# A change to a kernel

A Trainium2 kernel in raw Bass. Each change is traced through the code before it is run; then its result is given, and at the end why.

## The inputs

From the reference program:

~~~python
D_MODEL = 2048
BATCH = 1
SEQ = 256
DEPTH = 1
DEC_BATCH = 8
DEC_SEQ = 1
PAST_LEN = 1024
PAGE_SIZE = 128
EPS = 1e-6
NEG_INF = -1e30
F32 = jnp.float32
POOL_WINDOWS = (2, 4, 8, 16)
POOL_GROUP = D_MODEL // 8
POOL_WIDTH = POOL_GROUP * len(POOL_WINDOWS)
POOL_HIST = max(POOL_WINDOWS) - 1
DIL_CONFIGS = ((128, 1), (512, 4), (2048, 16))
N_DIL = len(DIL_CONFIGS)
DIL_HEAD_DIM = 128
DIL_HEADS = D_MODEL // 256
DIL_WIDTH = DIL_HEADS * DIL_HEAD_DIM
DIL_BLOCK = 128
GLA_HEADS = 4
GLA_KEY_WIDTH = D_MODEL // 2
GLA_VAL_WIDTH = D_MODEL
GLA_DK = GLA_KEY_WIDTH // GLA_HEADS
GLA_DV = GLA_VAL_WIDTH // GLA_HEADS
GLA_RANK = 16
GLA_TAU = 16.0
GLA_CHUNK = 64
N_BRANCH = 3
COL_SIZES = (POOL_WIDTH,) + (DIL_WIDTH,) * (3 * N_DIL) + (GLA_KEY_WIDTH, GLA_KEY_WIDTH, GLA_VAL_WIDTH, GLA_VAL_WIDTH, GLA_RANK, N_BRANCH * D_MODEL)
N_IN = sum(COL_SIZES)
REL_BUCKETS = 32
REL_MAX_DIST = 2048
N_REL_HEADS = N_DIL * DIL_HEADS
MEM_LEN = 256
X_HEADS = 4
D_FF = 11 * D_MODEL // 4
~~~

The reference program's inputs, by name, type and shape:

~~~text
x_prompt: float32 [1, 256, 2048]
x_sample: float32 [8, 1, 2048]
state_pool: float32 [1, 8, 15, 1024]
cache_dil1_kv: float32 [1, 8, 128, 2, 8, 128]
cache_dil2_kv: float32 [1, 8, 512, 2, 8, 128]
cache_dil3_kv: float32 [1, 8, 1024, 2, 8, 128]
state_gla: float32 [1, 8, 4, 256, 512]
cache_mem_kv: float32 [1, 8, 256, 2, 4, 256]
state_ffn_conv: float32 [1, 8, 2, 11264]
mem_prompt: float32 [1, 256, 2048]
rel_bias: float32 [32, 24]
norm_mix_pre: float32 [1, 2048]
norm_mix_post: float32 [1, 2048]
w_in: float32 [1, 2048, 22544]
pool_w: float32 [1, 4, 256, 256]
pool_scale: float32 [1, 1024]
gla_w_a2: float32 [1, 16, 1024]
gla_b_a: float32 [1, 1024]
gla_norm: float32 [1, 2048]
w_br_pool: float32 [1, 1024, 2048]
w_br_dil: float32 [1, 1024, 2048]
w_br_gla: float32 [1, 2048, 2048]
w_mix_out: float32 [1, 2048, 2048]
norm_x_pre: float32 [1, 2048]
norm_x_post: float32 [1, 2048]
norm_mem: float32 [1, 2048]
w_xq: float32 [1, 2048, 1024]
w_xkv: float32 [1, 2048, 2048]
w_xo: float32 [1, 1024, 2048]
norm_ffn_pre: float32 [1, 2048]
norm_ffn_post: float32 [1, 2048]
w_up: float32 [1, 2048, 11264]
conv_w: float32 [1, 3, 11264]
conv_b: float32 [1, 11264]
w_down: float32 [1, 5632, 2048]
~~~

## The kernel

This version passes the check below. Parts that the changes do not touch are left out, as marked.

~~~python
from contextlib import ExitStack
import numpy as np
import concourse.bass as bass
from concourse import mybir
from concourse.alu_op_type import AluOpType as ALU
F32 = mybir.dt.float32
F32R = mybir.dt.float32r
ACT = mybir.ActivationFunctionType
AX = mybir.AxisListType
ds = bass.ds
P = 128
D = 2048
NP = 256
NS = 8
T = NP + NS
# ... lines 16 to 29 left out
DSLOTS = (128, 128, 64)
CACHE = (128, 512, 1024)
SSEEN = sum(DSLOTS)
H = 8
E = 128
# ... lines 35 to 38 left out
PC_MIXPRE, PC_MIXPOST, PC_XPRE, PC_XPOST, PC_MEM, PC_FPRE, PC_FPOST = range(0, 112, 16)
PC_PSCALE, PC_BA, PC_GNORM, PC_CW, PC_CB = 112, 120, 128, 144, 408
# ... lines 41 to 51 left out
    def at(self, name, body=0):
        return self.sem, body * self.n + (self.n + self.names.index(name) + 1)
class Phase:
    def __init__(self, book, slots, outs, bodies):
        self.c0, self.slots, self.outs = book["c"], slots, outs
# ... lines 57 to 60 left out
        self.evac = book["evac"]
# ... lines 62 to 73 left out
    def before(self, b, i=0):
        return self.evac[b], i * self.outs.count(b) + (self.base[b] + 1)
def build(nc, A):
    with ExitStack() as ctx:
# ... lines 78 to 85 left out
        def at(name, shape, off, dt=F32):
            return nc.alloc_sbuf_tensor_at(name, shape, dtype=dt, offset=off, align_bytes=8)
        TB = T * 4
        W_RAW, W_HI, W_LO = (region(RING * SLOT * 4) for _ in range(3))
        R_HH, R_HL = (region(KB * TB) for _ in range(2))
        R_YH, R_YL = (region(FH * TB) for _ in range(2))
        R_M = region(KB * TB)
        R_X = region(KB * TB)
        R_CONST = region(512 * 2 + 2048)
        R_Z = region(21984)
# ... lines 96 to 105 left out
        ident = at("identity", [P, P], R_CONST)
# ... lines 107 to 109 left out
        onehot = at("onehot", [33, 3 * 383 + SSEEN + 3], R_Z + 2560)
# ... lines 111 to 149 left out
        vcache = at("v_cache", [P, 3, NS, E], R_X)
        s1 = at("scores_late", [P, 3, NP], R_X + 12288)
        s0 = at("scores_early", [P, 3, P], R_X + 15360)
        yt3, yt4 = R_YH + 8 * TB, R_YL + 8 * TB
        kcache = at("k_cache", [P, NS, E], yt3)
# ... lines 155 to 176 stand in the diff
        UW, UP, US = 400, 15, 272
        u_ctx = at("pool_context", [P, 4, UW], R_X)
        wsum = [at(f"pool_window_sums{n}", [P, 2, UW], R_X + 6400 + 3200 * n) for n in range(2)]
# ... lines 180 to 222 left out
            return (sqr, cg, cv)[t % 9 // 3][:, t % 3, :]
        bank = [ctx.enter_context(nc.psum_tensor(f"bank{b}", [P, 512], F32)) for b in range(8)]
        d_toep = nc.dram_tensor("scratch_bias", [3, 8, 384], F32, kind="Internal").ap()
# ... lines 226 to 232 stand in the diff
        slot_loaded = [sem(f"slot{r}_loaded") for r in range(RING)]
        hi_ready = sem("weights_hi_ready")
        lo_ready = sem("weights_lo_ready")
        projected = sem("slots_projected")
        evac = [sem(f"bank{b}_emptied") for b in range(3)]
        book = {"c": 0, "bank": {0: 0, 1: 0, 2: 0}, "evac": evac}
# ... lines 239 to 250 left out
        for kind, n in DB_SLOTS:
# ... lines 252 to 276 left out
        def steps(name, names):
            counted.append(Steps(sem(name), names))
            return counted[-1]
        A_SET = steps("scalar_setup", "sq0 sq2 root sx0 sx2 " + " ".join(f"hi{t}" for t in range(KB)))
        V_SET = steps("vector_setup", "sq1 var rstd sx1 par tz0 tz1 tz2 sb " + " ".join(f"lo{t}" for t in range(KB)) + " sel")
        P_SET = steps("tensor_setup", "par tz0 tz1 tz2 sb " + " ".join(f"x{t}" for t in range(KB)))
        G_SET = steps("gpsimd_setup", "ident0 ident ones neg stat keep1 keep apart rows0")
        A_PRE = steps("scalar_gate", "abs0 exp0 ln0 abs1 exp1 ln1 ea")
        DEC = [slice(0, 2), slice(2, 8)]
        V_PRE = steps("vector_gate", " ".join(f"z{t}" for t in range(8)) + " " + " ".join(
            f"min{n} scale{n} " + " ".join(f"scan{t}" for t in range(d.start, d.stop)) for n, d in enumerate(DEC)))
# ... lines 288 to 295 left out
        A_GT = steps("scalar_gla_tail", " ".join(f"sd{b}_{t}" for b in range(NS) for t in range(2))
                     + " om0 om1 om2 om3 os sq root yh0 yh1 yh2 yh3")
        V_GT = steps("vector_gla_tail", "qm " + " ".join(f"sn{b}_{t}" for b in range(NS) for t in range(2))
                     + " var rstd on osr yl0 yl1 yl2 yl3")
        P_GT = steps("tensor_gla_tail", " ".join(f"os{b}" for b in range(NS)) + " ot ssq")
        A_DIL = steps("scalar_dil", "kv0 kv1 e1 e0")
        V_DIL = steps("vector_dil", "b1_0 b0_0 qk0 b1_1 b0_1 m0 sc0 b1_2 b0_2 qk1 mx1 mx0 rc n1 n0")
# ... lines 303 to 309 stand in the diff
        V_DB = steps("vector_dil_branch", " ".join(f"add{n}" for n in range(KB)))
        A_PO = steps("scalar_pool", "h0 d0 h1 d1 h2 d2 h3 d3 " + " ".join(f"y{t}" for t in range(8)))
# ... lines 312 to 320 left out
        A_MH = steps("scalar_merged", "m0 m1 m2 m3")
        V_MH = steps("vector_merged", "m0 m1 m2 m3 zero")
# ... lines 323 to 368 left out
        A_X = steps("scalar_x", x_names({"qs": "qt", "sm": "se", "ps": "ps", "po": "om0 om1 om2 om3", "pv": "xo",
# ... lines 370 to 400 left out
        dq_st = sem("dil_q_stored")
        bs_in = sem("bias_sample_loaded")
        k_in = sem("k_cache_loaded")
        k2_in = sem("k_cache_third_group_loaded")
        v_in = sem("v_cache_loaded")
        qb_in = sem("q_spread_loaded")
        kv_st = [sem(f"kv{g}_stored") for g in range(3)]
        qs_st = [sem(f"qkv_sample{g}_stored") for g in range(3)]
# ... lines 409 to 438 left out
        def load(sp, p, j, i, parts):
            sp.wait_ge(lo_ready, p.c(j, i) * 2 + 2)
            r = p.s(j)
            for b0, nb, width, src in parts:
                sp.dma_start(raw[:, r, b0 * P:b0 * P + nb * width].rearrange("p (k n) -> p k n", n=width),
                             src.rearrange("(k p) n -> p k n", p=P)).then_inc(slot_loaded[r], 16)
# ... lines 445 to 468 left out
        def turn(out, in_, rows):
            return nc.tensor.transpose(out, in_, ident[0:rows, 0:rows])
# ... lines 471 to 475 left out
        def wait_loop(pool, *waits):
            for s, value in waits:
                pool.wait_ge(s, value)
            pool.sem_inc(gpsimd_turns, 1)
        def wait_here(sp, *waits):
            for s, value in waits:
# ... lines 482 to 487 stand in the diff
        mem_cache = A["cache_mem_kv"][0].rearrange("b (m p) v h e -> v h p b m e", p=P)
        block = ctx.enter_context(nc.Block())
        @block.sync
        def _(sp):
# ... lines 492 to 511 left out
                return [(0, 8, 2 * P, w[:, ds(i * 2 * P, 2 * P)])]
            def k_load(h, g):
                wait_here(sp, V_DT.at("sc2", h - 1) if g == 0 else V_DIL.at("sc0", h))
# ... lines 515 to 524 stand in the diff
            def dil_loads(h, first):
                for j in range(9):
                    if not first:
                        if j == 2:
                            k_load(h - 1, 1)
                        if j == 3:
                            v_load(h - 1)
                    if j == 5:
                        if first:
                            sp.wait_ge(bt_made, 48)
                            sp.wait_ge(projected, PH_DIL.c(0))
                        bias_load(h)
                    load(sp, PH_DIL, j, h, w_cols(h * E + (COL_DIL + 3 * DIL_W * (j // 3) + DIL_W * (j % 3))))
# ... lines 538 to 552 left out
                    load(sp, p_e, q, 0, pair_src(w, 6 + q))
            def dil_last(j):
                if j == 1:
                    k_load(7, 1)
                if j == 2:
                    v_load(7)
            for j in range(DR):
                load(sp, PH_DIL_G, j, 0, gate_src(1, j))
                dil_last(j)
            for j, (kind, n) in enumerate(DB_SLOTS):
                load(sp, PH_DIL_B, j, 0, pair_src(A["w_br_dil"][0], n) if kind == "pair" else gate_src(1, n))
            sp.wait_ge(*G_DT.at("st2", 7))
            sp.wait_ge(*P_DT.at("pvs", 7))
# ... lines 566 to 628 left out
        def _(pool):
# ... lines 630 to 643 left out
            nc.gpsimd.memset(g_qm[:, :, :, :], 0.0).then_inc(G_SET("apart"), 1)
# ... lines 645 to 647 left out
            pool.wait_ge(*V_SET.at("sb"))
            pool.dma_start(d_sbias[:, 0:SSEEN + 3], sbias_all[:, 0:SSEEN + 3]).then_inc(bias_stored, 16)
# ... lines 650 to 679 left out
            def v_spread(h, q):
# ... lines 681 to 683 left out
                else:
                    wait_loop(pool, V_GT.at(f"sn{2 * q - 3}_1", h))
                rows = d_vs[ds(h, 1), 2 * q:2 * q + 2, :].rearrange("a b v -> a (b v)")
                pool.dma_start(g_vb[:, 2 * r:2 * r + 2, :].rearrange("p b v -> p (b v)"),
                               rows.to_broadcast([P, 1024])).then_inc(vb_in[r], 16)
            def gla_tail(h):
                for q in range(4):
                    wait_loop(pool, V_GT.at(f"sn{2 * q + 1}_1", h))
# ... lines 692 to 702 left out
            for q in range(3):
                pool.wait_ge(ss_out[q], state_count(3 if q == 0 else q, 3))
            pool.wait_ge(S_stored, 4 * 16)
# ... lines 706 to 717 stand in the diff
                    if g or m:
# ... lines 719 to 726 stand in the diff
            def dil_body(h):
                dil_group(h, 0, G_DIL("st0"))
# ... lines 729 to 735 stand in the diff
            with pool.Fori(1, 8) as h:
                dil_tail(h - 1)
                dil_body(h)
            dil_tail(7)
            pool.wait_ge(*P_DT.at("pvs", 7))
# ... lines 741 to 753 left out
            def key_rows(n):
                pool.wait_ge(*V_KV.at(f"t{4 * n + 3}"))
                cols = slice(n * 512, n * 512 + 512)
# ... lines 757 to 793 left out
        def _(act):
# ... lines 795 to 797 left out
            for name, r0 in groups:
                src = A[name].rearrange("l (t p) -> (l t) p", p=P)
                act.dma_start(prow[r0:r0 + src.shape[0], 0, :], src).then_inc(par_loaded, 16)
# ... lines 801 to 828 left out
            for t in range(KB):
                act.wait_ge(*P_SET.at(f"x{t}"))
                nc.scalar.activation(h_hi[:, t, :], bank[3 + t % 5][:, 0:T], ACT.Copy,
                                     scale=param(PC_MIXPRE, t)).then_inc(A_SET(f"hi{t}"), 1)
# ... lines 833 to 907 left out
            def gla_tail(k, h):
                if k < 5:
                    for b in TAIL_SEQS[k]:
                        act.wait_ge(ss_in[b // 2 % 3], state_count(b // 2, h))
                        for t in range(2):
                            st = pair_state(b)[:, t, :]
                            nc.scalar.activation(st, st, ACT.Copy, scale=la[:, ds(h * 2 + t, 1), NP + b])\
                                .then_inc(A_GT(f"sd{b}_{t}"), 1)
                if k == 5:
                    act.wait_ge(*P_GT.at("os7", h))
                    for c in range(4):
                        rows = slice(32 * c, 32 * c + NS)
# ... lines 920 to 930 left out
                if k == 8:
# ... lines 932 to 934 left out
                    for v in range(4):
                        nc.scalar.activation(y_hi[:, ds(h * 4 + v, 1), :], g_o[:, v:v + 1, :], ACT.Copy,
                                             scale=param(PC_GNORM, h * 4 + v)).then_inc(A_GT(f"yh{v}"), 1)
# ... lines 938 to 940 left out
            for j in range(GR):
# ... lines 942 to 945 left out
                nc.scalar.activation(gates[j][:, 0, :], bank[p.outs[j]][:, 0:T], ACT.Sigmoid).then_inc(evac[p.outs[j]], 1)
# ... lines 947 to 949 left out
            for j, (kind, n) in enumerate(GB_SLOTS):
                act.wait_ge(projected, p.c(j) + 1)
                if kind == "gate":
                    act.wait_ge(*p.saved(GB_SLOTS.index(("branch", n - GR))))
                    nc.scalar.activation(gates[n - GR][:, 0, :], bank[p.outs[j]][:, 0:T], ACT.Sigmoid)\
                        .then_inc(evac[p.outs[j]], 1)
                split_hi(act, p, j)
            def copy(out, in_):
                return nc.scalar.activation(out, in_, ACT.Copy)
            def dil_body(h, tail, first=False):
                p = PH_DIL
                for j in range(9):
                    g = j // 3
                    act.wait_ge(projected, p.c(j, h) + 1)
# ... lines 964 to 970 stand in the diff
                        g = (3, 8).index(j)
                        act.wait_ge(*P_DIL.at(f"kv{g}", h))
                        act.wait_ge(*G_DIL.at(f"st{g}", h - 1))
                        act.wait_ge(*P_DT.at("pv", h - 1))
                        copy(kvtok[:, g, :, :, :].rearrange("p v m e -> p (v m e)"), bank[6][:, :])\
                            .then_inc(A_DIL(f"kv{g}"), 1)
                    if j == 8:
                        for n, (sc, st, mx) in enumerate(((s1, 0, "mx1"), (s0, 1, "mx0"))):
                            act.wait_ge(*V_DIL.at(mx, h))
                            flat = sc[:, :, :].rearrange("p g k -> p (g k)")
                            nc.scalar.activation(flat, flat, ACT.Exp, bias=dst[:, st:st + 1],
                                                 accum_out=dst[:, 2 + st:3 + st]).then_inc(A_DIL(("e1", "e0")[n]), 1)
            def dil_tail(k, h):
                if k == 0:
                    act.wait_ge(*P_DT.at("kv2", h))
                    act.wait_ge(*G_DT.at("st2", h - 1))
                    copy(kvtok[:, 2, :, :, :].rearrange("p v m e -> p (v m e)"), bank[6][:, :])\
                        .then_inc(A_DT("kv2"), 1)
                if k == 1:
                    for g in (0, 2):
                        act.wait_ge(*P_DT.at(f"pt{g}", h))
                        copy(pT[:, g, :], bank[3 + g][:, 0:384]).then_inc(A_DT(f"pt{g}"), 1)
                if k == 2:
                    act.wait_ge(*P_DT.at("pv", h))
                    copy(y_hi[:, ds(h, 1), 0:NP], bank[7][:, None, 0:NP]).then_inc(A_DT("yh"), 1)
# ... lines 996 to 1001 stand in the diff
                                         accum_out=dss[:, 1:2]).then_inc(A_DT("se"), 1)
                if k == 6:
# ... lines 1004 to 1010 stand in the diff
                        rows = slice(32 * c, 32 * c + NS)
                        copy(dom[rows, :], bank[3][rows, 0:E]).then_inc(A_DT(f"om{c}"), 1)
                if k == 8:
                    act.wait_ge(*P_DT.at("pvs", h))
                    copy(y_hi[:, ds(h, 1), NP:T], bank[3][:, None, E:E + NS]).then_inc(A_DT("yhs"), 1)
# ... lines 1016 to 1019 left out
            def pair_gates(p_g, p_b, p_e, ring, tail, early=None):
                for j in range(4):
                    act.wait_ge(projected, p_g.c(j) + 1)
                    nc.scalar.activation(ring[:, j, :], bank[p_g.outs[j]][:, 0:T], ACT.Sigmoid)\
                        .then_inc(evac[p_g.outs[j]], 1)
# ... lines 1025 to 1028 left out
                with act.Fori(0, 3) as i:
                    for j in range(6):
                        act.wait_ge(projected, p_b.c(j, i) + 1)
                        if j % 3:
# ... lines 1033 to 1035 left out
                            nc.scalar.activation(ring[:, 2 * q + r, :], bank[p_b.outs[k]][:, 0:T], ACT.Sigmoid)\
                                .then_inc(evac[p_b.outs[k]], 1)
# ... lines 1038 to 1043 left out
            def dil_gate(p, j, k, n):
                act.wait_ge(projected, p.c(j) + 1)
                if n == 4:
                    act.wait_ge(*P_DT.at("qs2", 7))
                if n >= DR:
                    act.wait_ge(*p.saved(DB_OUT["pair", (n - DR) // 2, (n - DR) % 2]))
                nc.scalar.activation(gates_d[n % DR][:, :], bank[p.outs[k]][:, 0:T], ACT.Sigmoid).then_inc(evac[p.outs[k]], 1)
# ... lines 1051 to 1058 left out
            for j in range(8):
# ... lines 1060 to 1068 left out
                copy(u[:, US + 15:US + 16 * NS:16], ps[:, NP:T]).then_inc(evac[PH_PU.outs[j]], 1)
                split_hi(act, PH_PU, j)
                if j % 2:
# ... lines 1072 to 1076 left out
                    copy(y_hi[:, 8 + 2 * g:10 + 2 * g, :], pdiff[:, :, :]).then_inc(A_PO(f"d{g}"), 1)
            def pool_scaled(k):
                if k != 4:
                    return
                for t in range(8):
# ... lines 1082 to 1085 left out
                    nc.scalar.activation(y_hi[:, t, :], bank[PH_PW.outs[t]][:, 0:T], ACT.Copy,
                                         scale=param(PC_PSCALE, t)).then_inc(A_PO(f"y{t}"), 1)
# ... lines 1088 to 1171 left out
            def x_piece(w, h):
# ... lines 1173 to 1190 left out
                if w == "sm":
# ... lines 1192 to 1194 left out
                    nc.scalar.activation(ssx[:, :], bank[7][0:NS, 0:NP], ACT.Exp, scale=1.0 / 16, bias=xss[:, 1:2],
                                         accum_out=xss[:, 2:3]).then_inc(A_X(f"se_{h}"), 1)
# ... lines 1197 to 1317 left out
        def _(pe):
# ... lines 1319 to 1359 left out
            def gla_head(h, tail):
                p = PH_GLA
                for j in range(12):
# ... lines 1363 to 1399 left out
                    def inter(name):
                        for v in range(4):
                            for t in range(2):
                                mm = nc.tensor.matmul(bank[5][:, v * P:v * P + P], g_S[:, t, v * P:v * P + P],
                                                      g_qt[:, t, P:NP], start=False, stop=v == 3 and t == 1,
                                                      skip_group_check=True)
# ... lines 1406 to 1422 left out
            def gla_tail(k, h):
                if 1 <= k < 6:
                    for b in TAIL_SEQS[k - 1]:
                        pe.wait_ge(*V_GT.at(f"sn{b}_1", h))
# ... lines 1427 to 1460 left out
            def y_ready(n):
                return V_GT.at("yl3", 2) if n < 12 else V_GT.at(f"yl{n - 12}", 3)
# ... lines 1463 to 1465 left out
            def dil_scores(h, g):
                p = PH_DIL
                pe.wait_ge(*p.saved(3 * g + 1, h))
                if g == 0:
                    pe.wait_ge(*A_DT.at("pt2", h - 1))
                    pe.wait_ge(*V_DT.at("pt1", h - 1))
                else:
                    pe.wait_ge(*V_DIL.at(f"b0_{g - 1}", h))
                q, k = qkvT[:, 3 * g, :], qkvT[:, 3 * g + 1, :]
# ... lines 1475 to 1478 left out
            def dil_turn(h, g, st):
                pe.wait_ge(*PH_DIL.saved(3 * g + 2, h))
                pe.wait_ge(*(A_DT.at("kv2", h - 1) if g == 0 else A_DIL.at(f"kv{g - 1}", h)))
                for v in range(2):
                    for m in range(2):
                        mm = turn(bank[6][:, (2 * v + m) * P:(2 * v + m + 1) * P],
# ... lines 1485 to 1493 stand in the diff
                    if j == 5:
                        pe.wait_ge(*V_DIL.at("qk0", h))
# ... lines 1496 to 1500 left out
            def dil_tail(k, h, last=False):
                if k == 0:
                    dil_turn(h, 2, P_DT)
                if k == 1:
                    pe.wait_ge(*V_DIL.at("n0", h))
                    pe.wait_ge(*V_DT.at("yls", h - 1))
                    for g in range(3):
                        for n, src in enumerate((s0[:, g, :], s1[:, g, 0:P], s1[:, g, P:NP])):
                            mm = turn(bank[3 + g][:, n * P:n * P + P], src, P)
                        mm.then_inc(P_DT(f"pt{g}"), 1)
                if k == 2:
                    pe.wait_ge(*A_DT.at("kv2", h))
                    pe.wait_ge(*V_DT.at("qk2", h))
                    pe.wait_ge(*A_DT.at("pt2", h))
                    pe.wait_ge(*V_DT.at("pt1", h))
                    for g in range(3):
                        nc.tensor.matmul(bank[7][:, 0:NP], kvtok[:, g, 1, 0, :], pT[:, g, 0:NP], start=g == 0, stop=False,
                                         skip_group_check=True)
                        mm = nc.tensor.matmul(bank[7][:, P:NP], kvtok[:, g, 1, 1, :], pT[:, g, NP:384], start=False,
                                              stop=g == 2, skip_group_check=True)
                    mm.then_inc(P_DT("pv"), 1)
# ... lines 1522 to 1545 stand in the diff
                                                  start=g == 0 and b < 4, stop=g == 2 and b >= 4)
# ... lines 1547 to 1557 stand in the diff
                dil_body(h, lambda k: dil_tail(k, h - 1))
            def pair_products(p_g, p_b, p_e, x_hi, x_lo, tail, ready):
                for j in range(4):
# ... lines 1561 to 1579 left out
            for j, (kind, n) in enumerate(DB_SLOTS):
                for r in range(2 if kind == "pair" else 1):
                    mm = product(pe, PH_DIL_B, j, DB_OUT[kind, n, r], 0,
                                 over(y_hi, y_lo, 8, r * P, 0, 2 * P) if kind == "pair" else H_BLOCKS, fresh=r == 0,
                                 each=(lambda b: V_DT.at("yls", 6 + b // 7)) if j + r == 0 else None)
                mm.then_inc(projected, 1)
            def new_rows(g):
# ... lines 1587 to 1590 left out
                for t in range(2):
                    u = u_ctx[:, 2 * (g % 2) + t, :]
                    turn(out[0:15, t * P:t * P + P], u[:, UP + NP - 15:UP + NP], P)
                    mm = turn(out[0:NS, NP + t * P:NP + t * P + P], u[:, US + 15:US + 16 * NS:16], P)
# ... lines 1595 to 1657 left out
            def kv_turn(n):
# ... lines 1659 to 1661 left out
                src = kT[n // 4][:, n % 4, :] if n < 8 else kvr[:, n % 2, :]
# ... lines 1663 to 1867 left out
        def _(dve):
# ... lines 1869 to 1885 left out
            nc.vector.tensor_copy(sbias_all[:, 0:SSEEN + 3], bank[6][0:8, 0:SSEEN + 3]).then_inc(V_SET("sb"), 1)
# ... lines 1887 to 1923 left out
            def gla_head(h, tail):
                p = PH_GLA
                for j in range(12):
# ... lines 1927 to 1976 left out
                    if j == 10:
                        dve.wait_ge(*P_GLA.at("u1", h))
                        dve.wait_ge(*V_GLA.at("S0_1", h))
                        for t in range(2):
                            nc.vector.scalar_tensor_tensor(
                                out=g_S[:, t, :], in0=g_S[:, t, :], scalar=g_dec[:, t, 3:4], in1=bank[6 + t][:, :],
                                op0=ALU.mult, op1=ALU.add).then_inc(V_GLA(f"S1_{t}"), 1)
            def gla_tail(k, h):
# ... lines 1985 to 1989 left out
                if k < 5:
                    for b in TAIL_SEQS[k]:
                        dve.wait_ge(vb_in[b // 2 % 2], h * 32 + (b // 4 * 16 + 16))
                        dve.wait_ge(*A_GT.at(f"sd{b}_1", h))
                        for t in range(2):
                            st = pair_state(b)[:, t, :]
                            nc.vector.scalar_tensor_tensor(out=st, in0=g_vb[:, b % 4, :],
                                                           scalar=g_ks[:, ds(h * 2 + t, 1), b], in1=st,
                                                           op0=ALU.mult, op1=ALU.add).then_inc(V_GT(f"sn{b}_{t}"), 1)
                if k == 7:
# ... lines 2000 to 2005 left out
                    nc.vector.tensor_tensor(g_o[:, :, :], g_o[:, :, :], g_rstd[:, None, :].to_broadcast([P, 4, T]),
# ... lines 2007 to 2009 left out
                if k == 8:
                    dve.wait_ge(*V_GT.at("osr", h))
                    for v in range(4):
                        dve.wait_ge(*A_GT.at(f"yh{v}", h))
                        row = ds(h * 4 + v, 1)
                        nc.vector.scalar_tensor_tensor(out=y_lo[:, row, :], in0=g_o[:, v:v + 1, :],
                                                       scalar=param(PC_GNORM, h * 4 + v),
                                                       in1=y_hi[:, row, :].bitcast(F32),
                                                       op0=ALU.mult, op1=ALU.subtract).then_inc(V_GT(f"yl{v}"), 1)
# ... lines 2019 to 2028 left out
            for j, (kind, n) in enumerate(GB_SLOTS):
                dve.wait_ge(projected, p.c(j) + 1)
                if kind == "branch":
                    dve.wait_ge(*(PH_GLA_G.saved(n) if n < GR else p.saved(GB_SLOTS.index(("gate", n)))))
                    nc.vector.tensor_tensor(merged[:, n:n + 1, :], gates[n % GR][:, :, :], bank[p.outs[j]][:, None, 0:T],
                                            ALU.mult).then_inc(evac[p.outs[j]], 1)
                split_lo(dve, p, j)
            SC = float(E) ** -0.5
            def dil_bias(h, g):
# ... lines 2038 to 2041 left out
                nc.vector.scalar_tensor_tensor(out=s1[:, g, :], in0=late, scalar=SC, in1=btab[:, g, :],
                                               op0=ALU.mult, op1=ALU.add).then_inc(V_DIL(f"b1_{g}"), 1)
                nc.vector.scalar_tensor_tensor(out=s0[:, g, :], in0=bank[5][:, g * P:g * P + P], scalar=SC,
                                               in1=btab[:, g, P:NP], op0=ALU.mult, op1=ALU.add)\
                    .then_inc(V_DIL(f"b0_{g}"), 1)
# ... lines 2047 to 2057 stand in the diff
                nc.vector.tensor_reduce(sct[0:n, g, :], kcache[0:n, :, :], AX.X, ALU.add).then_inc(st(f"sc{g}"), 1)
            def dil_body(h, tail):
                p = PH_DIL
# ... lines 2061 to 2073 stand in the diff
                    if j == 8:
                        dve.wait_ge(*V_DIL.at("b0_2", h))
                        for n, sc in enumerate((s1, s0)):
# ... lines 2077 to 2084 left out
            def dil_tail(k, h):
                if k == 0:
                    dil_qk(h, 2, V_DT, G_DT.at("st2", h - 1))
                if k == 1:
                    dve.wait_ge(*P_DT.at("pt1", h))
                    nc.vector.tensor_copy(pT[:, 1, :], bank[4][:, 0:384]).then_inc(V_DT("pt1"), 1)
                    dil_cached(h, 1, V_DT)
                if k == 2:
                    dve.wait_ge(*A_DT.at("yh", h))
# ... lines 2094 to 2122 stand in the diff
                    nc.vector.reciprocal(dss[:, 2:3], dss[:, 1:2]).then_inc(V_DT("src"), 1)
# ... lines 2124 to 2133 stand in the diff
                    nc.vector.tensor_tensor(y_lo[:, row, NP:T], bank[3][:, None, E:E + NS],
                                            y_hi[:, row, NP:T].bitcast(F32), ALU.subtract).then_inc(V_DT("yls"), 1)
            nc.vector.memset(psT[:, :, :, :], 0.0).then_inc(V_DS("apart"), 1)
            nc.vector.memset(dom[:, :], 0.0).then_inc(V_DS("rows0"), 1)
            nc.vector.tensor_reduce(dsel[:, :], ident[:, :].rearrange("p (c r) -> p r c", r=32)[:, 0:NS, :], AX.X, ALU.add)\
# ... lines 2139 to 2142 left out
            def pair_sums(p_g, p_b, p_e, ring, tmp, tail, B, E_, early=None):
# ... lines 2144 to 2151 left out
                def pair(p, j, k, i, g0, n, S, s0, gate_wait):
                    dve.wait_ge(projected, p.c(j, i) + 1)
                    for r in range(2):
                        dve.wait_ge(*gate_wait(g0 + r))
                        if S is E_ and s0 == 0:
                            dve.wait_ge(*B.at(f"add{r + 2}", 2))
                        else:
                            dve.wait_ge(*S.at(f"add{(s0 + r + 2) % 4}", i if s0 else i - 1))
                        nc.vector.tensor_tensor(tmp[:, r, :], ring[:, g0 + r, :], bank[p.outs[k + r]][:, 0:T], ALU.mult)\
                            .then_inc(evac[p.outs[k + r]], 1)
                        dve.wait_ge(*p.saved(k + r, i))
                        m = merged[:, ds(n + r, 1), :]
                        nc.vector.tensor_tensor(m, m, tmp[:, r:r + 1, :], ALU.add).then_inc(S(f"add{s0 + r}"), 1)
# ... lines 2165 to 2179 left out
            for j, (kind, q) in enumerate(DB_SLOTS):
                if kind == "pair":
                    p = PH_DIL_B
                    dve.wait_ge(projected, p.c(j) + 1)
                    for r in range(2):
                        n, k = 2 * q + r, DB_OUT["pair", q, r]
                        dve.wait_ge(*(PH_DIL_G.saved(n) if n < DR else p.saved(DB_OUT["gate", n, 0])))
                        if q:
                            dve.wait_ge(*V_DB.at(f"add{n - 2}"))
                        nc.vector.tensor_tensor(dtmp[:, r, :], gates_d[n % DR][:, :], bank[p.outs[k]][:, 0:T], ALU.mult)\
                            .then_inc(evac[p.outs[k]], 1)
                        dve.wait_ge(*p.saved(k))
                        nc.vector.tensor_tensor(merged[:, n:n + 1, :], merged[:, n:n + 1, :], dtmp[:, r:r + 1, :], ALU.add)\
                            .then_inc(V_DB(f"add{n}"), 1)
# ... lines 2194 to 2209 left out
            for j in range(8):
# ... lines 2211 to 2218 left out
                src = u
                dve.wait_ge(*A_PO.at(f"h{g}"))
                for k in range(g + 1):
# ... lines 2222 to 2226 left out
                    src = wsum[k % 2]
# ... lines 2228 to 2345 left out
            def cached(h, b, mt):
                dve.wait_ge(*x_loaded_cache("k", h, b // 4))
                keys = x_buffer("k", h)[:, b, mt, :]
                return nc.vector.tensor_tensor_reduce(
                    out=keys, in0=keys, in1=bank[5 + (b // 2) % 2][:, (b % 2) * NP:(b % 2 + 1) * NP],
                    scale=1.0, scalar=0.0, op0=ALU.mult, op1=ALU.add, accum_out=xsct[:, mt, b:b + 1])
# ... lines 2352 to 2564 left out
def kernel(**inputs):
# ... lines 2566 to 2569 left out
    for name in _INS + ["onehot"]:
        a = np.ascontiguousarray(inputs[name]) if name != "onehot" else bias_onehot()
        arrays[f"in_{name}"] = a
        A[name] = nc.dram_tensor(f"in_{name}", a.shape, mybir.dt.from_np(a.dtype), kind="ExternalInput").ap()
    for name, shape in _OUTS:
        A[name] = nc.dram_tensor(f"out_{name}", shape, F32, kind="ExternalOutput").ap()
# ... lines 2576 to 2578 left out
~~~

## The check

Each version is built for the chip and then run in the instruction-level simulator with its race detector on. The run must end, and the outputs must be finite and agree with the reference within bounds. A version can fail by a data race, a semaphore race, a deadlock, NaN or inf, wrong values, a read of memory that it has not written, or a refusal by the build. The simulator fills memory that was never written with NaN and refuses most reads of bytes that still belong to an earlier tile.

## Change 1, to the kernel above

~~~diff
--- before.py
+++ after.py
@@ -155,22 +155,19 @@
         qspread = at("q_spread", [P, NS, E], yt3 + 4096)
         kvtok = at("kv_tokens", [P, 3, 2, 2, E], yt3 + 8192)
         pT = at("probs_turned", [P, 3, 384], yt4)
-        qkvs = at("qkv_sample", [NS, 3, 384], yt4 + 4608)
+        qkvs = at("qkv_sample", [3 * NS, 3, E], yt4 + 4608)
         btab = at("bias_table", [P, 3, NP], yt4 + 9216)
         bsamp = at("bias_sample", [NS, 324], yt4 + 12288)
-        qkvT = at("qkv", [P, 9, T], R_Z)
+        qkvT = at("qkv", [P, 9, NP], R_Z)
+        qkvsT = at("qkv_of_samples", [P, 9, NS], R_Z + 9216)
         gates2 = at("gates_pool", [P, 4, T], R_Z + 9504)
         DR = 9
         gates_d = [at(f"gate_dil{n}", [P, T], R_Z + (9504 + n * TB if n < 4 else (n - 4) * TB)) for n in range(DR)]
         ssamp = at("scores_sample", [NS, 324], R_Z + 13728)
-        vnew = at("v_new", [NS, 3, E], R_Z + 15040)
-        qk_junk = at("qk_product", [NS, E], R_Z + 16576)
         sct = at("scores_sample_slots", [P, 3, NS], R_Z + 17088)
         psT = at("probs_sample_apart", [P, 3, NS, NS], R_Z + 19552)
         dom = at("o_sample_tokens", [P, E], R_Z + 20320)
         dsel = at("sum_of_column_tiles", [P, NS], R_Z + 20832)
-        pdiag = at("new_key_probs", [NS, 3, NS], R_Z + 17280)
-        snew = at("new_key_scores", [NS, 4], R_Z + 17376)
         dst = at("softmax_stats", [P, 8], R_Z + 17392)
         dss = at("softmax_stats_sample", [NS, 4], R_Z + 17424)
         dtmp = at("gated_dil", [P, 2, T], R_Z + 17440)
@@ -226,7 +223,7 @@
         d_sbias = nc.dram_tensor("scratch_sample_bias", [8, 324], F32, kind="Internal").ap()
         d_vs = nc.dram_tensor("scratch_gla_v", [4, NS, 512], F32, kind="Internal").ap()
         d_btab = nc.dram_tensor("scratch_bias_table", [3, 8, P, NP], F32, kind="Internal").ap()
-        d_q = nc.dram_tensor("scratch_dil_q", [8, 3, NS, E], F32, kind="Internal").ap()
+        d_qkv = nc.dram_tensor("scratch_dil_qkv", [8, 3, 3, NS, E], F32, kind="Internal").ap()
         THREE = [0, 1, 2]
         GATE_BANKS = [0, 1, 2, 0]
         PAIR_BANKS = [1, 2, 0, 1, 2, 0, 2, 0]
@@ -303,7 +300,7 @@
         P_DIL = steps("tensor_dil", "s_0 kv0 qs0 s_1 s_2 kv1 qs1")
         G_DIL = steps("gpsimd_dil", "st0 st1")
         A_DT = steps("scalar_dil_tail", "kv2 pt0 pt2 yh se ps0 ps1 om0 om1 om2 om3 yhs")
-        V_DT = steps("vector_dil_tail", "qk2 pt1 m1 sc1 yl nw0 nw1 nw2 vn m2 sc2 sb sbn smx src sn dg0 dg1 dg2 yls")
+        V_DT = steps("vector_dil_tail", "qk2 pt1 m1 sc1 yl m2 sc2 sb smx src sn yls")
         P_DT = steps("tensor_dil_tail", "kv2 qs2 pt0 pt1 pt2 pv sct pst po pvs")
         V_DS = steps("vector_dil_setup", "apart rows0 sel")
         G_DT = steps("gpsimd_dil_tail", "st2")
@@ -482,6 +479,10 @@
                 sp.wait_ge(s, value)
             sp.sem_inc(sp_turns, 1)
         caches = [A[f"cache_dil{g + 1}_kv"][0] for g in range(3)]
+        ROWS = (DSLOTS[0], DSLOTS[1], DSLOTS[2] + 3)
+        NEW = slice(DSLOTS[2], DSLOTS[2] + 3)
+        def new_row(kind, h):
+            return d_qkv[ds(h, 1), kind].rearrange("a g b e -> (a g) b e")
         def cache_rows(g, kv, h):
             n = DSLOTS[g]
             return caches[g][:, 0:CACHE[g]:DILS[g], kv, ds(h, 1), :].rearrange("b s a e -> s b (a e)"), n
@@ -515,10 +516,11 @@
                 src, n = cache_rows(g, 0, h)
                 sp.dma_start(kcache[0:n, :, :], src).then_inc(k_in, 16)
             def v_load(h):
-                wait_here(sp, P_DT.at("po", h - 1))
+                wait_here(sp, P_DT.at("po", h - 1), (dq_st, h * 48 + 48))
                 for g in range(3):
                     src, n = cache_rows(g, 1, h)
                     sp.dma_start(vcache[0:n, g, :, :], src).then_inc(v_in, 16)
+                sp.dma_start(vcache[NEW, 2, :, :], new_row(2, h)).then_inc(v_in, 16)
             def bias_load(h):
                 wait_here(sp, V_DIL.at("b0_2", h - 1))
                 sp.dma_start(btab[:, :, :], d_btab[:, ds(h, 1)].rearrange("g a q k -> q (g a) k")).then_inc(bt_in, 16)
@@ -706,12 +708,14 @@
             def dil_group(h, g, step):
                 new = A[f"dil{g + 1}_s"][0]
                 wait_loop(pool, (V_DT if g == 2 else V_DIL).at(f"qk{g}", h))
-                pool.dma_start(d_q[ds(h, 1), g].rearrange("a b e -> (a b) e"), qkvs[:, g, 0:E]).then_inc(dq_st, 16)
+                pool.dma_start(d_qkv[ds(h, 1), :, g].rearrange("a v b e -> (a v) b e"), qkvs[:, g, :]).then_inc(dq_st, 16)
                 wait_loop(pool, (dq_st, h * 48 + (16 * g + 16)), V_DT.at("m2", h - 1) if g == 0
                           else V_DIL.at("m0", h) if g == 1 else V_DT.at("m1", h))
-                row = d_q[ds(h, 1), g].rearrange("a b e -> a (b e)")
-                pool.dma_start(qspread[:, :, :].rearrange("p b e -> p (b e)"), row.to_broadcast([P, NS * E]))\
+                row, n = d_qkv[ds(h, 1), 0, g].rearrange("a b e -> a (b e)"), DSLOTS[g]
+                pool.dma_start(qspread[0:n, :, :].rearrange("p b e -> p (b e)"), row.to_broadcast([n, NS * E]))\
                     .then_inc(qb_in, 16)
+                if g == 2:
+                    pool.dma_start(qspread[NEW, :, :], new_row(0, h)).then_inc(qb_in, 16)
                 wait_loop(pool, (A_DT if g == 2 else A_DIL).at(f"kv{g}", h))
                 dst_p = A[f"dil{g + 1}_p"][0, 0]
                 for m in range(2):
@@ -719,8 +723,8 @@
                         t0 = m * P if g else 0
                         pool.dma_start(dst_p[t0:t0 + P, :, ds(h, 1), :].rearrange("t v a e -> t v (a e)"),
                                        kvtok[:, g, :, m, :]).then_inc(kv_st[g], 16)
-                pool.dma_start(new[:, 0, :, ds(h, 1), :].rearrange("b v a e -> b v (a e)"),
-                               qkvs[:, g, E:3 * E].rearrange("b (v e) -> b v e", e=E)).then_inc(qs_st[g], 16)
+                pool.dma_start(new[:, 0, :, ds(h, 1), :].rearrange("b v a e -> v b (a e)"),
+                               qkvs[NS:3 * NS, g, :]).then_inc(qs_st[g], 16)
                 for s, v in ((kv_st[g], h * (32 if g else 16) + (32 if g else 16)), (qs_st[g], h * 16 + 16)):
                     pool.wait_ge(s, v)
                 pool.sem_inc(step, 1)
@@ -729,7 +733,7 @@
                 dil_group(h, 1, G_DIL("st1"))
             def dil_tail(h):
                 dil_group(h, 2, G_DT("st2"))
-                wait_loop(pool, V_DT.at("sbn", h - 1))
+                wait_loop(pool, V_DT.at("sb", h - 1))
                 pool.dma_start(bsamp[:, 0:SSEEN + 3], d_sbias[ds(h, 1), 0:SSEEN + 3].to_broadcast([NS, SSEEN + 3]))\
                     .then_inc(bs_in, 16)
             dil_body(0)
@@ -964,7 +968,8 @@
                     if first and j == 0:
                         act.wait_ge(*PH_GLA_B.saved(len(GB_SLOTS) - 1))
                     act.wait_ge(*(P_DT if g == 2 else P_DIL).at(f"qs{g}", h - 1))
-                    copy(qkvT[:, j, :], bank[p.outs[j]][:, 0:T]).then_inc(evac[p.outs[j]], 1)
+                    copy(qkvsT[:, j, :], bank[p.outs[j]][:, NP:T])
+                    copy(qkvT[:, j, :], bank[p.outs[j]][:, 0:NP]).then_inc(evac[p.outs[j]], 1)
                     split_hi(act, p, j, h)
                     tail(j)
                     if j in (3, 8):
@@ -996,6 +1001,8 @@
                     act.wait_ge(*V_DT.at("sc1", h))
                     src, n = cache_rows(2, 0, h)
                     act.dma_start(kcache[0:n, :, :], src).then_inc(k2_in, 16)
+                    act.wait_ge(dq_st, h * 48 + 48)
+                    act.dma_start(kcache[NEW, :, :], new_row(1, h)).then_inc(k2_in, 16)
                 if k == 5:
                     act.wait_ge(*V_DT.at("smx", h))
                     nc.scalar.activation(ssamp[:, 0:SSEEN + 3], ssamp[:, 0:SSEEN + 3], ACT.Exp, bias=dss[:, 0:1],
@@ -1004,7 +1011,7 @@
                     act.wait_ge(*P_DT.at("pst", h))
                     apart = psT[:, :, :, :].rearrange("p g b c -> p g (b c)")[:, :, 0:NS * NS:NS + 1]
                     copy(apart[:, 0:2, :], bank[7][:, 0:16].rearrange("p (g b) -> p g b", b=NS)).then_inc(A_DT("ps0"), 1)
-                    copy(apart[0:64, 2, :], bank[7][0:64, 16:24]).then_inc(A_DT("ps1"), 1)
+                    copy(apart[0:ROWS[2], 2, :], bank[7][0:ROWS[2], 16:24]).then_inc(A_DT("ps1"), 1)
                 if k == 7:
                     act.wait_ge(*P_DT.at("po", h))
                     for c in range(4):
@@ -1485,9 +1492,7 @@
                                   qkvT[:, 3 * g + 1 + v, m * P:m * P + P], P)
                 mm.then_inc(st(f"kv{g}"), 1)
                 pe.wait_ge(*(V_DT.at("yl", h - 1) if g == 0 else A_DT.at("ps1", h - 1) if g == 1 else V_DIL.at("qk1", h)))
-                for v in range(3):
-                    mm = turn(bank[7][0:NS, v * P:v * P + P], qkvT[:, 3 * g + v, NP:T], P)
-                mm.then_inc(st(f"qs{g}"), 1)
+                turn(bank[7][0:3 * NS, 0:E], qkvsT[:, 3 * g:3 * g + 3, :].rearrange("p v b -> p (v b)"), P).then_inc(st(f"qs{g}"), 1)
             def dil_body(h, tail):
                 for j in range(9):
                     product(pe, PH_DIL, j, j, h, H_BLOCKS).then_inc(projected, 1)
@@ -1522,24 +1527,23 @@
                 if k == 5:
                     pe.wait_ge(*V_DT.at("sc2", h))
                     for g in range(3):
-                        n = DSLOTS[g]
+                        n = ROWS[g]
                         mm = turn(bank[7][0:NS, g * P:g * P + n], sct[0:n, g, :], n)
                     mm.then_inc(P_DT("sct"), 1)
                 if k == 6:
                     pe.wait_ge(*V_DT.at("sn", h))
-                    for g in range(3):
-                        n = DSLOTS[g]
-                        mm = nc.tensor.matmul(bank[7][0:n, NS * g:NS * g + NS], ssamp[:, g * P:g * P + n],
-                                              ident[0:NS, 0:NS], start=True, stop=True)
+                    nc.tensor.matmul(bank[7][:, 0:NS], ssamp[:, 0:P], ident[0:NS, 0:NS], start=True, stop=True)
+                    for g in (1, 2):
+                        n = ROWS[g]
+                        mm = turn(bank[7][0:n, NS * g:NS * g + NS], ssamp[:, g * P:g * P + n], NS)
                     mm.then_inc(P_DT("pst"), 1)
                 if k == 7:
                     pe.wait_ge(*A_DT.at("ps1", h))
-                    pe.wait_ge(*V_DT.at("dg2", h))
-                    pe.wait_ge(v_in, h * 48 + 48)
+                    pe.wait_ge(v_in, h * 64 + 64)
                     if not last:
                         pe.wait_ge(*V_DIL.at("b1_1", h + 1))
                     for g in range(3):
-                        n = DSLOTS[g]
+                        n = ROWS[g]
                         for b in range(NS):
                             r = 32 * (b % 4)
                             mm = nc.tensor.matmul(bank[3][r:r + NS, 0:E], psT[0:n, g, b, :], vcache[0:n, g, b, :],
@@ -1547,11 +1551,8 @@
                     mm.then_inc(P_DT("po"), 1)
                 if k == 8:
                     pe.wait_ge(*A_DT.at("om3", h))
-                    for g in range(3):
-                        nc.tensor.matmul(bank[3][:, E:E + NS], vnew[:, g, :], pdiag[:, g, :], start=g == 0, stop=False,
-                                         skip_group_check=True)
-                    nc.tensor.matmul(bank[3][:, E:E + NS], dom[:, :], dsel[:, :], start=False, stop=True,
-                                     skip_group_check=True).then_inc(P_DT("pvs"), 1)
+                    nc.tensor.matmul(bank[3][:, E:E + NS], dom[:, :], dsel[:, :], start=True, stop=True)\
+                        .then_inc(P_DT("pvs"), 1)
             dil_body(0, lambda k: None)
             pe.wait_ge(*V_DS.at("sel"))
             with pe.Fori(1, 8) as h:
@@ -2047,11 +2048,11 @@
             def dil_qk(h, g, st, saved):
                 dve.wait_ge(*(P_DT if g == 2 else P_DIL).at(f"qs{g}", h))
                 dve.wait_ge(*saved)
-                nc.vector.tensor_copy(qkvs[:, g, :], bank[7][0:NS, 0:384]).then_inc(st(f"qk{g}"), 1)
+                nc.vector.tensor_copy(qkvs[:, g, :], bank[7][0:3 * NS, 0:E]).then_inc(st(f"qk{g}"), 1)
             def dil_cached(h, g, st):
-                n = DSLOTS[g]
-                dve.wait_ge(qb_in, h * 48 + (16 * g + 16))
-                dve.wait_ge(*((k2_in, h * 16 + 16) if g == 2 else (k_in, h * 32 + (16 * g + 16))))
+                n = ROWS[g]
+                dve.wait_ge(qb_in, h * 64 + (16, 32, 64)[g])
+                dve.wait_ge(*((k2_in, h * 32 + 32) if g == 2 else (k_in, h * 32 + (16 * g + 16))))
                 nc.vector.tensor_tensor(kcache[0:n, :, :], kcache[0:n, :, :], qspread[0:n, :, :], ALU.mult)\
                     .then_inc(st(f"m{g}"), 1)
                 dve.wait_ge(*st.at(f"m{g}", h))
@@ -2061,13 +2062,11 @@
                 for j in range(9):
                     split_lo(dve, p, j, h)
                     if j == 3:
-                        dve.wait_ge(*V_DT.at("vn", h - 1))
                         dil_qk(h, 0, V_DIL, G_DIL.at("st0", h - 1))
                     tail(j)
                     if j % 3 == 2:
                         dil_bias(h, j // 3)
                     if j == 8:
-                        dve.wait_ge(*V_DT.at("vn", h - 1))
                         dil_qk(h, 1, V_DIL, G_DIL.at("st1", h - 1))
                     if j == 5:
                         dil_cached(h, 0, V_DIL)
@@ -2094,29 +2093,16 @@
                     row = ds(h, 1)
                     nc.vector.tensor_tensor(y_lo[:, row, 0:NP], bank[7][:, None, 0:NP], y_hi[:, row, 0:NP].bitcast(F32),
                                             ALU.subtract).then_inc(V_DT("yl"), 1)
-                    dve.wait_ge(*V_DT.at("qk2", h))
-                    for g in range(3):
-                        if g:
-                            dve.wait_ge(*V_DT.at(f"nw{g - 1}", h))
-                        nc.vector.tensor_tensor_reduce(out=qk_junk[:, :], in0=qkvs[:, g, 0:E], in1=qkvs[:, g, E:2 * E],
-                                                       scale=1.0, scalar=0.0, op0=ALU.mult, op1=ALU.add,
-                                                       accum_out=snew[:, g:g + 1]).then_inc(V_DT(f"nw{g}"), 1)
-                    dve.wait_ge(*P_DT.at("pvs", h - 1))
-                    nc.vector.tensor_copy(vnew[:, :, :], qkvs[:, :, 2 * E:3 * E]).then_inc(V_DT("vn"), 1)
                 if k == 3:
                     dil_cached(h, 2, V_DT)
                 if k == 5:
                     dve.wait_ge(*P_DT.at("sct", h))
-                    dve.wait_ge(*V_DT.at("nw2", h))
                     dve.wait_ge(bs_in, h * 16 + 16)
                     dve.wait_ge(*P_DT.at("pst", h - 1))
-                    nc.vector.scalar_tensor_tensor(out=ssamp[:, 0:SSEEN], in0=bank[7][0:NS, 0:SSEEN], scalar=SC,
-                                                   in1=bsamp[:, 0:SSEEN], op0=ALU.mult, op1=ALU.add)\
+                    nc.vector.scalar_tensor_tensor(out=ssamp[:, 0:SSEEN + 3], in0=bank[7][0:NS, 0:SSEEN + 3], scalar=SC,
+                                                   in1=bsamp[:, 0:SSEEN + 3], op0=ALU.mult, op1=ALU.add)\
                         .then_inc(V_DT("sb"), 1)
-                    nc.vector.scalar_tensor_tensor(out=ssamp[:, SSEEN:SSEEN + 3], in0=snew[:, 0:3], scalar=SC,
-                                                   in1=bsamp[:, SSEEN:SSEEN + 3], op0=ALU.mult, op1=ALU.add)\
-                        .then_inc(V_DT("sbn"), 1)
-                    dve.wait_ge(*V_DT.at("sbn", h))
+                    dve.wait_ge(*V_DT.at("sb", h))
                     nc.vector.tensor_reduce(dss[:, 0:1], ssamp[:, 0:SSEEN + 3], AX.X, ALU.max, negate=True)\
                         .then_inc(V_DT("smx"), 1)
                     dve.wait_ge(*A_DT.at("se", h))
@@ -2124,10 +2110,6 @@
                     dve.wait_ge(*V_DT.at("src", h))
                     nc.vector.tensor_scalar(ssamp[:, 0:SSEEN + 3], ssamp[:, 0:SSEEN + 3], dss[:, 2:3], None, ALU.mult)\
                         .then_inc(V_DT("sn"), 1)
-                    dve.wait_ge(*V_DT.at("sn", h))
-                    for g in range(3):
-                        nc.vector.tensor_scalar(pdiag[:, g, :], ident[0:NS, 0:NS], ssamp[:, SSEEN + g:SSEEN + g + 1],
-                                                None, ALU.mult).then_inc(V_DT(f"dg{g}"), 1)
                 if k == 8:
                     dve.wait_ge(*A_DT.at("yhs", h))
                     row = ds(h, 1)
~~~

### Trace

1. Hunks in order.
 - Layout: `qkvs` becomes [24, 3, 128]; `qkvT` shrinks to 256 columns; `qkvsT` is new at R_Z+9216; `vnew`, `qk_junk`, `pdiag`, `snew` go.
 - `d_q` becomes `d_qkv` [8, 3, 3, 8, 128].
 - `V_DT` loses nw0-2, vn, sbn, dg0-2.
 - `ROWS` = (128, 128, 67), `NEW` = 64:67, `new_row`.
 - `v_load`: a wait on `dq_st` and a fourth DMA.
 - gpsimd: q/k/v store, narrower `qspread` loads, extra row load, sample store from rows 8:24, `sb` for `sbn`.
 - ScalarE: two evacuating copies, new k rows, `ps1` over 67 rows.
 - TensorE: one turn for `qs`, 67-row turns and matmuls, `v_in` 64 per head, shorter `pvs`.
 - VectorE: 24-row copy, new counts, one `sb`, new-key work removed.

2. Layout. `qkvT` is 9·256·4 = 9216 B and `qkvsT` is 9·8·4 = 288 B, ending at 9504, where `gates2` starts. `gates_d` 4..8 cover 0..5280, inside `qkvT`, and n == 4 waits `qs2` of head 7. `qkvs` takes 1536 B of its former 4608. No overlap.

3. `V_DT` in issue order: k=0 qk2; k=1 pt1, m1, sc1; k=2 yl; k=3 m2, sc2; k=5 sb, smx, src, sn; k=8 yls. This is the new list, and no printed wait uses a removed name.

4. Who writes `qkvsT` before the turn? ScalarE copies it from `bank[..][:, NP:T]`, then copies `qkvT` and increments evac. The Trainium skill gives ScalarE a strict FIFO queue, and `dil_turn` waits `saved(3 * g + 2, h)`. Overwriting by the next head waits `qs{g}` of h-1, the last TensorE read. Closed.

5. Row order. The turn of 24 columns gives row v·8+b. The store goes to `d_qkv[h, v, g, b]`, and rows 8:24 are k then v, matching "v b (a e)". Do a [3, 8, 128] side and a [24, 128] side fit one DMA? Element order and count agree. The Trainium skill does not say whether the builder requires equal shapes, so this stays a residual risk.

6. Counts. `qb_in` receives 16, 16 and 32 per head; waits are h·64 + 16, 32, 64. `k2_in` receives 32, waited at h·32+32. `v_in` receives 64, waited at 64. Each is a full count. `dq_st` stores are issued one at a time, each waited by gpsimd, so 48 means all three groups. No foreign increment can meet these waits.

7. Overwrites. `kcache[NEW]` comes after `sc1`; `qspread[NEW]` after `m1`; `vcache[NEW]` after `po` of h-1. Removing `vn` leaves `qkvs` read only by gpsimd DMAs, which st0, st1 and st2 cover. `bsamp` is reloaded after `sb`, its only reader now.

8. Values. Rows 64, 65, 66 hold groups 0, 1, 2 for q, k and v. The `sct` turn places them in columns 320..322, beside `bsamp[:, 320:323]`, as `snew` was. The `pst` turn gives 67 rows, `ps1` copies 67, and `po` contracts 67. `psT` is zeroed off the diagonal. `pvs` sums `dom` by `dsel` with start=True after `om3`. Correct.

9. Bank 7 order: pv, yl, qs0, qk0 (TensorE waits it at j == 5), sct, sb, sn, pst, ps1, qs1, qk1, qs2, qk2, pv. Every handover has a printed wait. No conflict.

10. ScalarE's `dq_st` wait follows `sc1` of the same head. The group-2 store needs only `qk2`, already issued by VectorE at k=0, and gpsimd's group 1 of that head. No cycle there.

11. Can the SP queue block itself with the new wait? In `dil_loads(h)`, at j == 3, `v_load(h - 1)` runs before `load(sp, PH_DIL, 3, h, ...)`. For h = 1 it waits `dq_st` ≥ 48, so the group-2 store of head 0. That store waits `V_DT` `qk2` of head 0, issued by VectorE in `dil_tail(0, 0)`, called by body 1 at j = 0, after `split_lo(dve, p, 0, 1)`. The old wait, `po` of an earlier head, made no such demand.

12. Which load does that `split_lo` need? Its body is left out, as is RING. Printed facts bound both. `load` waits `lo_ready`, so raw slot r is reused after the split of its earlier job. The split at j follows `projected` ≥ c(j)+1 on ScalarE, so product j has freed hi slot r; the job that fits slot r next is c(j)+RING.

13. RING by bytes. HH, HL: 2·16·1056 = 33792. YH, YL need at least 8448+14336 = 22784 B each, hence 22 tiles (44 feed-forward tiles halved): 46464. M and X: 33792. R_CONST 3072, R_Z 21984. Sum 139104. A load of 16 blocks by 128 columns is 8192 B, so the three W regions cost 24576 B per slot. Three slots give 212832 of the about 208 KiB usable that the Trainium skill states; four do not fit, and two leave 24 KiB idle. RING = 3 is strongly indicated.

14. Run body 1 with RING = 3. SP has issued loads j = 0, 1, 2 and stands at `v_load(0)`. TensorE runs product 0 and issues `qs2` of head 0. VectorE at j = 0 enters `split_lo` for job c(0)+3, the load j = 3, which SP has not issued. `qk2` lies behind it; gpsimd waits `qk2`, and SP waits `dq_st`. The circle closes.

15. Do the older waits keep their distance? `k_load(h-1, 1)` before load 2 waits `sc0`, at j = 5 of the earlier body, needing load 8 only. `bias_load` before load 5 waits `b0_2`, at j = 8, needing load 2 of this body. Both are safe at RING = 3. `dil_last(2)` puts `v_load(7)` ahead of gate load 3, the same shape as step 11.

16. Data, counts and values hold. The fault met first is the circle of step 14, certain on every schedule if the split runs three jobs ahead; that depth is inferred. Next is the DMA shape question of step 5. The forecast is a hang in body 1.

Verdict before the run: it deadlocks (chance of passing: 29 in 100).

### Result

The version deadlocked.

~~~text
DeadlockException: Deadlock detected!
simulate(): machine quiescent with 8 timeline(s) still parked — deadlock:
  Core 0: DVE waits for ACT, ACT waits for SP, SP waits for PL, PL waits for DVE.
  The program has branches, so an instruction said to be still to come may never run.
  Core 0: DVE is stuck at I-19510 (TensorTensor, kernel.py:434): weights_hi_ready (Sem103) is 186 and must be >= 187. ACT I-3120 (Activation, kernel.py:428) would add 1, but ACT is stuck at it; 303 more instructions would add to it.
  Core 0: ACT is stuck at I-3120 (Activation, kernel.py:428): slot0_loaded (Sem100) is 496 and must be >= 512. SP I-473 (DMACopy, kernel.py:440) adds 16 on each pass of its loop, and SP is stuck in that loop at I-523; 41 more instructions would add to it.
  Core 0: SP is stuck at I-523 (EventSemaphore, just before kernel.py:522): dil_q_stored (Sem201) is 32 and must be >= 48. PL I-1847 (DMACopy, kernel.py:711) would add 16, but comes 2 instructions after I-1840, where PL is stuck; 3 more instructions would add to it.
  Core 0: PL is stuck at I-1840 (EventSemaphore, just before kernel.py:711): vector_dil_tail (Sem129) is 12 and must be >= 13. DVE I-19523 (TensorCopy, kernel.py:2051) would add 1, but comes 5 instructions after I-19510, where DVE is stuck; 23 more instructions would add to it.
  Core 0: PE is stuck at I-9550 (EventSemaphore, just before kernel.py:1522): scalar_dil_tail (S
~~~

## Trying a fix

Steps 11 and 14 found this circle: DVE at `weights_hi_ready` 186 of 187, ACT at `slot0_loaded` 496 of 512, SP at `dil_q_stored` 32 of 48, PL at `vector_dil_tail` 12 of 13, which is `qk2` of head 0. The new v rows need a queue that never feeds `qk2`; ScalarE already waits `dq_st` there.

~~~diff
--- before.py
+++ after.py
@@ -517,9 +517,8 @@
                 sp.dma_start(kcache[0:n, :, :], src).then_inc(k_in, 16)
             def v_load(h):
-                wait_here(sp, P_DT.at("po", h - 1), (dq_st, h * 48 + 48))
+                wait_here(sp, P_DT.at("po", h - 1))
                 for g in range(3):
                     src, n = cache_rows(g, 1, h)
                     sp.dma_start(vcache[0:n, g, :, :], src).then_inc(v_in, 16)
-                sp.dma_start(vcache[NEW, 2, :, :], new_row(2, h)).then_inc(v_in, 16)
             def bias_load(h):
                 wait_here(sp, V_DIL.at("b0_2", h - 1))
@@ -1004,4 +1003,5 @@
                     act.wait_ge(dq_st, h * 48 + 48)
                     act.dma_start(kcache[NEW, :, :], new_row(1, h)).then_inc(k2_in, 16)
+                    act.dma_start(vcache[NEW, 2, :, :], new_row(2, h)).then_inc(k2_in, 16)
                 if k == 5:
                     act.wait_ge(*V_DT.at("smx", h))
@@ -1540,5 +1540,5 @@
                 if k == 7:
                     pe.wait_ge(*A_DT.at("ps1", h))
-                    pe.wait_ge(v_in, h * 64 + 64)
+                    pe.wait_ge(v_in, h * 48 + 48)
                     if not last:
                         pe.wait_ge(*V_DIL.at("b1_1", h + 1))
@@ -2053,5 +2053,5 @@
                 n = ROWS[g]
                 dve.wait_ge(qb_in, h * 64 + (16, 32, 64)[g])
-                dve.wait_ge(*((k2_in, h * 32 + 32) if g == 2 else (k_in, h * 32 + (16 * g + 16))))
+                dve.wait_ge(*((k2_in, h * 48 + 48) if g == 2 else (k_in, h * 32 + (16 * g + 16))))
                 nc.vector.tensor_tensor(kcache[0:n, :, :], kcache[0:n, :, :], qspread[0:n, :, :], ALU.mult)\
                     .then_inc(st(f"m{g}"), 1)
~~~

SP no longer waits for group 2's store, so load 3 can go out and `qk2` can follow. `k2_in` gains 48 per head, all from ScalarE, and VectorE waits for all of it; TensorE inherits that through `sc2` before `po`. ScalarE waited `po` of the previous head before its `om` copies, which covers the overwrite. A race or wrong value that the deadlock hid, above all in the 67-row steps, remains the main risk. Chance of passing: 80 in 100.

The patched version passed the check.

The run confirms the counts of 48 and the new DMA's place; nothing was run on a chip. "a queue that never feeds `qk2`" is false: ScalarE feeds it through `split_hi` at j = 0. Its `dq_st` wait is safe because it follows `sc1`, hence `qk2`, of that head. The patch cures the fault but makes VectorE's `m2` wait for the v rows too; ScalarE could instead increment `v_in`, with TensorE's 64 kept.

## Why change 1 failed

The deciding rule comes from the code: a queue's wait must not depend on work behind its own later load. The passing kernel waited in `v_load` only for `po` of the head before, which needs no `qk2` of the head being loaded. On a chip the circle would hang too; the Trainium skill's hang page lists unsatisfiable semaphore waits as a cause.

The trace in hindsight. The forecast was right, by the true cause. Step 11 decided it; step 14 closed the circle, and the message reports the same one, with ScalarE, which step 14 does not name, between VectorE and SP.

Step 13 is false in "YH, YL need at least 8448+14336 = 22784 B each": that holds for YH; the printed YL buffers end at 8448 + 13584 = 22032 B. The 22 tiles and the total of 139104 stand if, as is likely, one left-out size `FH` serves both.

Steps 12 to 14 rested on the left-out `RING` and `split_lo`. The result agrees with their depth: VectorE, at j = 0, needs slot 0, whose next load is load 3. Step 5's DMA shape doubt is settled for build and simulator, since the patched version keeps those lines. Step 15's `dil_last` case was never reached with the faulty wait in place; the patched version takes that wait out of `v_load` for head 7 as well.

To carry over. When a wait is added to a queue that also feeds prefetched loads, find the instruction that ends the wait and follow what stands in front of it, in its engine's program order and through that engine's own waits into the other engines. If any of that work needs a load still queued after the new wait, the queues form a circle. Here the gpsimd store stood behind the wait for `qk2`, and only VectorE's order put `qk2` behind the load.
